# A change to a kernel

A Trainium2 kernel in raw Bass. Each change is traced through the code before it is run; then its result is given, and at the end why.

## The inputs

From the reference program:

~~~python
D_MODEL = 1024
BATCH = 1
SEQ = 1024
DEPTH = 2
CHUNK = 64
N_A = DEPTH // 2
N_B = DEPTH - N_A
HEAD_DIM = 64
H_A = D_MODEL // HEAD_DIM
D_ATT = H_A * HEAD_DIM
Q_BLOCK = 128
H_B = D_MODEL // HEAD_DIM
KV_B = 4
GROUP_B = H_B // KV_B
WINDOW = 128
N_WIN_CHUNKS = WINDOW // CHUNK
D_FF = 2816
CONV_W = 3
EPS = 1e-6
NEG = -1e30
kernel_name = "yoco_fox_swa_sink_convffn_adaln"
_drawn_inputs = setup_inputs
def setup_inputs(seed: int = 0) -> dict:
    key = jax.random.key(seed)
    ks = jax.random.split(key, 24)
    D = D_MODEL
    nrm = jax.random.normal
    f32 = jnp.float32
    return {
        "x": nrm(ks[0], (BATCH, SEQ, D), f32),
        "c": nrm(ks[1], (BATCH, D), f32),
        "ada_w": nrm(ks[2], (DEPTH, D, 6 * D), f32) * (0.5 * D ** -0.5),
        "ada_b": nrm(ks[3], (DEPTH, 6 * D), f32) * 0.02,
        "norm1_g": 1.0 + 0.02 * nrm(ks[4], (DEPTH, D), f32),
        "norm2_g": 1.0 + 0.02 * nrm(ks[5], (DEPTH, D), f32),
        "a_w_in": nrm(ks[6], (N_A, D, 3 * D_ATT + H_A), f32) * D ** -0.5,
        "a_b_f": 2.0 + 0.5 * nrm(ks[7], (N_A, H_A), f32),
        "a_w_o": nrm(ks[8], (N_A, D_ATT, D), f32) * D_ATT ** -0.5,
        "kv_ada_w": nrm(ks[9], (D, 2 * D), f32) * (0.5 * D ** -0.5),
        "kv_ada_b": nrm(ks[10], (2 * D,), f32) * 0.02,
        "kv_norm_g": 1.0 + 0.02 * nrm(ks[11], (D,), f32),
        "kv_w": nrm(ks[12], (D, 2 * KV_B * HEAD_DIM), f32) * D ** -0.5,
        "b_w_q": nrm(ks[13], (N_B, D, H_B * HEAD_DIM), f32) * D ** -0.5,
        "b_sinks": nrm(ks[14], (N_B, H_B), f32),
        "b_w_o": nrm(ks[15], (N_B, H_B * HEAD_DIM, D), f32) * (H_B * HEAD_DIM) ** -0.5,
        "ffn_w_up": nrm(ks[16], (DEPTH, D, 2 * D_FF), f32) * D ** -0.5,
        "ffn_conv_w": nrm(ks[17], (DEPTH, CONV_W, 2 * D_FF), f32) * CONV_W ** -0.5,
        "ffn_conv_b": nrm(ks[18], (DEPTH, 2 * D_FF), f32) * 0.02,
        "ffn_w_down": nrm(ks[19], (DEPTH, D_FF, D), f32) * D_FF ** -0.5,
        "final_g": 1.0 + 0.02 * nrm(ks[20], (D,), f32),
    }
def setup_inputs(seed=0):
    import zlib
    import numpy as np
    out = dict(_drawn_inputs(seed))
    spreads = {}
    factors = {'norm1_g': 8.0,
     'norm2_g': 6.618,
     'kv_ada_b': 8.0,
     'kv_norm_g': 8.0,
     'b_sinks': 4.38,
     'ffn_conv_b': 7.198,
     'final_g': 2.937}
    for name, (base, spread) in spreads.items():
        noise = np.random.default_rng([zlib.crc32(name.encode()), seed]).standard_normal(out[name].shape)
        drawn = base * np.exp(spread * noise) if base else spread * noise
        out[name] = __import__('jax').numpy.asarray(drawn.astype(out[name].dtype))
    for name, factor in factors.items():
        out[name] = (out[name] * factor).astype(out[name].dtype)
    return out
~~~

## The kernel

This version passes the check below. Parts that the changes do not touch are left out, as marked.

~~~python
from contextlib import ExitStack
import numpy as np
import concourse.bass as bass
from concourse import mybir
F32 = mybir.dt.float32
F32R = mybir.dt.float32r
ALU = mybir.AluOpType
ACT = mybir.ActivationFunctionType
P = 128
D = 1024
S = 1024
HALF = 512
KT = D // P
HD = 64
NH = D // HD
# ... lines 16 to 19 left out
NG = 4
# ... lines 21 to 32 left out
SPL = 3
# ... lines 34 to 36 left out
G_N1, G_N2, G_KV, G_FIN = 0, 16, 32, 40
TASKS = [(0, kb) for kb in range(4)] + [(1, kb) for kb in range(8)]
NT = len(TASKS)
LAG = 3
# ... lines 41 to 68 stand in the diff
            ("A22", "T4", 2), ("S3", "T3", 3)]
T_AT = {"T1": 0, "T3": 1, "T2": 2, "T4": 3}
BLOCKS = 4 * NORMAL + 9 * (PAIRS - NORMAL) + 4
# ... lines 72 to 106 left out
def maxima_at(counts, at):
    a = sum(counts[:at])
    return range(a, a + counts[at])
def task_span(t):
    c, kb = TASKS[t]
    lo = max(kb * P, c * HALF)
    return lo, (c + 1) * HALF - lo
def qk_part(n):
    return (n % 2, n // 2) if n < 4 else (n % 4 // 2, n % 2)
def qk_pos(n):
# ... lines 117 to 134 stand in the diff
            stair, alibi, out_t):
    ctx = ExitStack()
    with ctx:
        base = (nc.sbuf_base + 63) // 64 * 64
        K_ = 1024
        def at(name, shape, dt, kb):
            return nc.alloc_sbuf_tensor_at(name, shape, dt, offset=base + int(kb * K_))
        def sem(name):
            return ctx.enter_context(nc.semaphore(name))
        H = at("H", [P, KT, 2, S], F32R, 0)
# ... lines 145 to 149 left out
        w_spl = at("w_spl", [P, SPL, 2, 1024], F32R, 104)
# ... lines 151 to 154 left out
        V = at("V", [P, KT, 2, 6, HD], F32R, 160)
# ... lines 156 to 234 left out
        def bank(i, lo=0, hi=HALF):
            return BK[i // 4][:, i % 4, lo:hi]
        def pair(i):
# ... lines 238 to 245 left out
        w_ready = sem("w_ready")
        w_used = sem("w_used")
# ... lines 248 to 278 left out
        qk_ps = sem("qk_ps")
        qk_hi = sem("qk_hi")
        qk_lo = sem("qk_lo")
        v_ps = sem("v_ps")
        v_hi = sem("v_hi")
        v_lo = sem("v_lo")
        m_ps = sem("m_ps")
        s_read = sem("s_read")
# ... lines 287 to 293 left out
        pv_ps = sem("pv_ps")
# ... lines 295 to 385 left out
        def _(sp):
            def load(pos, u, free):
                if free is not None:
                    sp.wait_ge(w_ready, free)
                sp.dma_start(w_raw[:, u % RAW, :], w_stream[pos]).then_inc(raw_in[u % RAW], 16)
# ... lines 391 to 396 left out
            for kt in range(KT):
                sp.dma_start(ada_raw0[:, kt], ada_t.rearrange("b p k -> p b k")[:, kt:kt + 9:8]).then_inc(ada0_in[kt], 16)
                if kt == 4:
                    load(2, 2, 1)
            def store_x(h):
                for j in range(4):
                    sp.wait_ge(dn_ev, 80 + 8 * h + 2 * j + 2)
                    sp.dma_start(dX.rearrange("k p s -> p k s")[:, 2 * j:2 * j + 2, half_of(h)],
                                 X[:, 2 * j:2 * j + 2, half_of(h)]).then_inc(x_out[h], 16)
            for pos in range(3, W_TILES):
                if pos in (W_KV + 2, W_KV + 3):
                    store_x(pos - W_KV - 2)
                if pos == W_KV + 3:
                    sp.dma_start(bias_s[:], alibi).then_inc(bias_in, 16)
# ... lines 411 to 417 stand in the diff
                layer = sum(pos - RAW >= w0 for w0 in W_FFN) - 1
                if layer >= 0 and pos - RAW < W_FFN[layer] + 3 * FT:
                    sp.wait_ge(b_ready, BLOCKS * layer + last_block_of(pos - RAW - W_FFN[layer]) + 1)
# ... lines 421 to 423 left out
            for h in range(2):
                for kt in range(KT):
                    sp.wait_ge(y_done, 8 * h + kt + 1)
                    sp.dma_start(out_t[kt, :, half_of(h)], Y[:, kt, half_of(h)]).then_inc(y_out, 16)
            sp.wait_ge(y_out, 16 * 16)
        @block.gpsimd
        def _(pool):
            def split(pos, u, raw_value, free):
                pool.wait_ge(raw_in[u % RAW], raw_value)
                if free is not None:
                    pool.wait_ge(w_used, free)
# ... lines 435 to 446 left out
                last.then_inc(w_ready, 1)
            def split_vg(pos):
# ... lines 449 to 454 left out
                last.then_inc(w_ready, 1)
# ... lines 456 to 459 left out
            pool.wait_ge(v_ps, 8)
            split(3, 3, 16 * 2, 1)
            split(4, 4, 16 * 3, 2)
            pool.wait_ge(w_ready, 5)
# ... lines 464 to 471 left out
            pool.memset(V[:, :, :, 1, :].bitcast(F32), 1.0).then_inc(rows_set, 1)
            pool.wait_ge(rows_set, 5)
            pool.memset(V[:, :, :, 4, :].bitcast(F32), 0.0).then_inc(rows_set, 1)
# ... lines 475 to 483 left out
            def ffn(layer):
# ... lines 485 to 497 left out
                for p in range(NORMAL):
                    halves = [(0, 0), (1, 0), (0, 1), (1, 1)] if p == 0 else [(0, 0), (0, 1), (1, 0), (1, 1)]
                    for i, (gv, half) in enumerate(halves):
                        b, t = 4 * p + i, 2 * p + gv
                        raw(t)
                        if b < 6:
                            pool.wait_ge(w_used, tile_order(w0) - SPL + b // 2 + 1)
# ... lines 505 to 543 left out
            def add_squares(n, m, h):
                pool.wait_ge(sq_done, SQ_0[n] + 8 * h + m + 1)
                first = ss[:, half_of(h)]
                if m == 1:
                    first = sq_at(n, 0, h)
# ... lines 549 to 570 left out
        def _(pe):
            def product(dst, stat, mov, ks=range(KT), release=0):
                for k in ks:
                    for a, b in ((0, 0), (0, 1), (1, 0)):
                        last = pe.matmul(dst, stat(k, a), mov(k, b), start=(k == 0 and a + b == 0),
                                         stop=(k == KT - 1 and a == 1))
                        if release:
                            last.then_inc(w_used, release)
                            release = 0
                return last
            def h_cols(lo, n):
                return lambda k, part: H[:, k, part, lo:lo + n]
            def w_tile(u):
                return lambda k, part: w_spl[:, u % SPL, part, k * P:k * P + P]
# ... lines 585 to 604 left out
            pe.wait_ge(w_ready, 2)
            pe.wait_ge(vg_in, 1)
            for k in range(KT):
                pe.wait_ge(h_lo, k + 1)
                for tt in range(8):
                    for a, b in ((0, 0), (0, 1), (1, 0)):
                        last = pe.matmul(bank(tt, 0, 272), H[:, k, a, tt * P:tt * P + P], wvg[:, k, b, :],
                                         start=(k == 0 and a + b == 0), stop=(k == KT - 1 and a == 1))
                        if k + tt + a + b == 0:
                            last.then_inc(w_used, 2)
                    if k == KT - 1:
                        last.then_inc(v_ps, 1)
# ... lines 617 to 624 stand in the diff
                        pe.wait_ge(v_lo, n + 1)
                    pe.wait_ge(w_ready, pos + 1)
                last = product(bank(4 + n if n < 4 else 6 + n % 2), w_tile(pos), h_cols(hh * HALF, HALF), [k],
                               release=release)
                if k == KT - 1:
                    last.then_inc(qk_ps, 1)
# ... lines 631 to 633 left out
            pe.wait_ge(v_lo, 8)
# ... lines 635 to 641 left out
            pe.wait_ge(z_v, 6)
            for i in range(8):
                last = pe.transpose(bank(i // 4, i % 4 * P, i % 4 * P + P)[0:16], negFT[:, i, :], id_f[:])
# ... lines 645 to 667 stand in the diff
                    pe.wait_ge(qk_lo, 4 + c // 2)
                if h and c in (0, 8):
                    pe.wait_ge(qk_lo, 8 if h == 1 else 2 * (4 * (h // 2) + (2 if c == 0 else 3)) + e + 1)
                if c == 0:
                    if h:
                        pe.wait_ge(m_rows, h)
                    else:
                        pe.wait_ge(z_v, 7)
                elif c == 1:
                    if h:
                        pe.wait_ge(s_read, NM * h)
                else:
                    pe.wait_ge(s_read, NM * h + c - 1)
                i, half = MAXIMA[c]
                k0 = half * HALF
                n = min(HALF, (i + 1) * P - k0)
                diagonal = half == i // 4
                last = pe.matmul(bank(c % 2, 0, n), QS[pp][:, e, i * P:i * P + P], KS[pp][:, e, k0:k0 + n],
                                 start=True, stop=True)
                if diagonal:
                    last = pe.matmul(bank(c % 2, n - P, n), id_r[:], mask_r[:], start=False, stop=True,
                                     skip_group_check=True)
                last.then_inc(m_ps, 1)
            def turn_max(h):
                pe.wait_ge(nm_done, 3 * h + 3)
                pe.transpose(bank(0, 0, P)[0:16], nmx[h % 2][:], id_f[:]).then_inc(mt_ps, 1)
            def score(g, T):
                h, t = 4 * g + T // NT, T % NT
                pp, e, n_task = h // 2 % 2, h % 2, 4 * NT * g + T
                c, kb = TASKS[t]
# ... lines 698 to 701 left out
                    pe.wait_ge(rows_set, 6)
                if n_task >= 2:
                    pe.wait_ge(p_exp, n_task - 1)
# ... lines 705 to 712 stand in the diff
                diagonal = kb >= 4 * c
                last = pe.matmul(bank(b, 0, n), KL[pp][:, e, kb * P:kb * P + P], QM[pp][:, e, lo:lo + n],
                                 start=False, stop=True)
# ... lines 716 to 719 left out
            def value(g, T):
                h, t = 4 * g + T // NT, T % NT
                hl, n_task = T // NT, 4 * NT * g + T
                c, kb = TASKS[t]
# ... lines 724 to 731 stand in the diff
                e = hl % 2
                high = V[:, kb, hl // 2, e:e + 2, :].rearrange("p a b -> p (a b)")
                low = V[:, kb, hl // 2, 3 + e:5 + e, :].rearrange("p a b -> p (a b)")
                slot = n_task % NP
                pe.matmul(dst, high, PH[slot][:, 0:n], start=(kb == 0), stop=False, skip_group_check=True)
                pe.matmul(dst, low, PH[slot][:, 0:n], start=False, stop=False, skip_group_check=True)
                pe.matmul(dst, high, PL[slot][:, 0:n], start=False, stop=(kb >= 4 * c),
                          skip_group_check=True).then_inc(pv_ps, 1)
            def out_step(layer, m, k, release=0):
                for hh in range(2):
                    last = product(bank(4 + 2 * ((m + 1) % 2) + hh), w_tile([W_OUT_A, W_OUT_B][layer] + m),
# ... lines 743 to 745 left out
            def out_first(layer, ks):
                for k in ks:
                    if k == 0:
                        pe.wait_ge(w_ready, tile_order([W_OUT_A, W_OUT_B][layer]) + 1)
                        if layer:
                            pe.wait_ge(qB_lo, 16)
                        else:
                            pe.wait_ge(qk_lo, 64)
                    pe.wait_ge(o_lo, 8 * layer + k + 1)
                    out_step(layer, 0, k, int(k == 0) * layer)
            for c in range(NM):
                maximum(0, c)
                if c < 4:
                    qk_step(3, 2 * c, int(c == 0))
                    qk_step(3, 2 * c + 1)
                else:
                    for i in (2 * c - 8, 2 * c - 7):
# ... lines 763 to 788 stand in the diff
                value(NG - 1, T)
            def out_tile(layer, m):
                pe.wait_ge(w_ready, tile_order([W_OUT_A, W_OUT_B][layer] + m) + 1)
# ... lines 792 to 795 left out
            def out_last(layer):
                for h in range(2):
                    for m in (LAST, LAST + 1):
                        if h == 0:
                            pe.wait_ge(w_ready, tile_order([W_OUT_A, W_OUT_B][layer] + m) + 1)
                            pe.wait_ge(wo_ev, 10 * layer + m - 1)
                        for k in range(KT):
                            last = product(bank(4 + 2 * ((m + 1) % 2) + h), w_tile([W_OUT_A, W_OUT_B][layer] + m),
# ... lines 804 to 808 left out
            def out_two(layer, ks):
                out_first(layer, ks)
                pe.wait_ge(w_ready, tile_order([W_OUT_A, W_OUT_B][layer] + 1) + 1)
                if layer:
                    pe.wait_ge(o_addB, 64)
                else:
                    pe.wait_ge(p_exp, NT * NH)
# ... lines 816 to 819 left out
            def ffn(layer):
# ... lines 821 to 834 left out
                def first_pair():
                    for h in range(2):
                        for k in range(KT):
# ... lines 838 to 840 left out
                            for gv in range(2):
                                for x, y in ((0, 0), (0, 1), (1, 0)):
# ... lines 843 to 846 left out
                                    if h + k + gv + x + y == 0:
                                        last.then_inc(w_used, 1)
# ... lines 849 to 942 left out
            pe.wait_ge(w_ready, tile_order(W_KV) + 1)
            for h in range(2):
                for kv, k in [(0, 0), (0, 1), (1, 0), (1, 1)] + [(i % 2, i // 2) for i in range(4, 2 * KT)]:
                    if kv == 0:
                        pe.wait_ge(h_lo, H_0[2] + 8 * h + k + 1)
                    if h + k == 0 and kv:
                        pe.wait_ge(w_ready, tile_order(W_KV + 1) + 1)
# ... lines 950 to 1041 left out
        def _(act):
# ... lines 1043 to 1047 left out
            def vg_high(pos):
                act.wait_ge(raw_in[pos], 16)
                nc.scalar.activation(wvg[:, 4 * pos:4 * pos + 4, 0, 0:256], w_raw[:, pos, :].rearrange("p (k n) -> p k n", n=256),
                                     ACT.Copy).then_inc(w_hi, 1)
# ... lines 1052 to 1074 left out
            def first_root():
                logs()
                act.wait_ge(sum_ps, 8)
                nc.scalar.activation(rstd[:], pair(0), ACT.Ln, bias=eps_s[:], scale=1.0 / D).then_inc(rt_done, 1)
# ... lines 1079 to 1086 left out
            def modulate(hn, used=None):
                sh = MODS[hn][2]
                for k in range(KT):
# ... lines 1090 to 1099 left out
                    nc.scalar.activation(H[:, k, 0], src, ACT.Identity, scale=a, bias=b).then_inc(h_hi, 1)
                    if hn == 0 and k == 5:
                        act.wait_ge(raw_in[0], 32)
                        nc.scalar.activation(w_spl[:, 2, 0], w_raw[:, 0], ACT.Copy).then_inc(w_hi, 1)
# ... lines 1104 to 1151 left out
            nc.scalar.activation(wvg[:, :, 0, 256:272], wf_raw[:], ACT.Copy).then_inc(const_r, 1)
            modulate(0)
            def load_negf(h):
                act.dma_start(negF[:, h % 2, :], dF[h:h + 1, :].partition_broadcast(P)[:, 0, :]
                              ).then_inc(nf_in[h % 2], 16)
# ... lines 1157 to 1163 left out
            def qk_high(n, e):
                pp, (is_k, hh) = n // 4 % 2, qk_part(n)
                act.wait_ge(qk_ps, n + 1)
                rows = bank(4 + n if n < 4 else 6 + n % 2)[64 * e:64 * e + 64]
                cols = slice(hh * HALF, hh * HALF + HALF)
                if is_k:
                    nc.scalar.activation(KS[pp][64:128, e, cols], rows, ACT.Copy)
                    nc.scalar.activation(KS[pp][0:64, e, cols], rows, ACT.Copy).then_inc(qk_hi, 1)
# ... lines 1172 to 1183 stand in the diff
                c, kb = TASKS[T % NT]
                n = task_span(T % NT)[1]
                act.wait_ge(s_ps, n_task + 1)
                if n_task >= NP:
                    act.wait_ge(pv_ps, n_task - NP + 1)
                nc.scalar.activation(PF[n_task % NP][:, 0:n], bank(4 + n_task % 2, 0, n), ACT.Exp,
                                     bias=negFT[:, kb, h:h + 1]).then_inc(p_exp, 1)
            def high_task(g, T):
                n_task = 4 * NT * g + T
                n = task_span(T % NT)[1]
                act.wait_ge(p_exp, n_task + 1)
                nc.scalar.activation(PH[n_task % NP][:, 0:n], PF[n_task % NP][:, 0:n], ACT.Copy).then_inc(p_hi, 1)
            def log_sums(chunk):
                h, c = chunk // 2, chunk % 2
                act.wait_ge(pv_ps, NT * h + 4 + 8 * c)
                if chunk >= 2:
                    act.wait_ge(o_add, chunk - 1)
                e = h % 2
                nc.scalar.activation(rec[64 * c:64 * c + 64, :], bank(2 + chunk % 2)[64 - 64 * e:128 - 64 * e],
                                     ACT.Ln).then_inc(o_ln, 1)
            def inverse_sums(chunk):
                c = chunk % 2
                act.wait_ge(o_ln, chunk + 1)
                nc.scalar.activation(rec[64 * c:64 * c + 64, :], rec[64 * c:64 * c + 64, :], ACT.Exp,
                                     scale=-1.0).then_inc(o_rec, 1)
            def send_head(h):
                act.wait_ge(o_add, 2 * (h + 1))
# ... lines 1211 to 1217 stand in the diff
                    if step == LAG + 2:
                        inverse_sums(chunk)
                    if step == LAG + 5 and chunk % 2 and chunk < 2 * 14:
                        send_head(chunk // 2)
            def load_x(j):
                act.dma_start(X[:, 2 * j:2 * j + 2], x_t.rearrange("k p s -> p k s")[
# ... lines 1224 to 1237 stand in the diff
            act.wait_ge(z_v, 7)
            act.dma_start(dF, nF16[:]).then_inc(f_out, 16)
            act.wait_ge(f_out, 16)
            load_negf(0)
            load_negf(1)
            for n in (2, 3, 4, 5):
# ... lines 1244 to 1257 stand in the diff
                    high_task(g, T)
                    for n in qk_done(g, T):
# ... lines 1260 to 1272 stand in the diff
                        if T == ADA_EARLY:
                            load_ada(0)
                        if T in X_EARLY:
# ... lines 1276 to 1280 left out
                        if T == CB_EARLY:
                            act.wait_ge(s_read, NM * (NH - 1))
                            act.dma_start(cbO[:], dC[0:1, :].partition_broadcast(P)[:, 0, :]).then_inc(cbo_in, 16)
            act.wait_ge(o_add, 31)
            nc.scalar.activation(H[:, 7, 0, 0:HALF], O_st[:, 0:HALF], ACT.Copy)
            log_sums(31)
            inverse_sums(31)
            act.wait_ge(o_add, 32)
            nc.scalar.activation(H[:, 7, 0, HALF:S], O_st[:, HALF:S], ACT.Copy).then_inc(o_hi, 1)
            act.wait_ge(pv_ps, NT * NH)
# ... lines 1291 to 1298 left out
            def ffn(layer):
                n0, d0 = BLOCKS * layer, 96 * layer
                def t_high(kk, which):
                    act.wait_ge(tt_f, 12 * layer + 3 * kk + (1 if which == 0 else 3))
                    nc.scalar.activation(TB[:, kk, 0, 2 * which:2 * which + 2, :], (T13, T24)[which][:],
                                         ACT.Copy).then_inc(tt_hi, 1)
                def block_high(p, i):
# ... lines 1306 to 1321 left out
                    nc.scalar.activation(block_at(layer, b, 0), src, ACT.Copy).then_inc(b_hi, 1)
# ... lines 1323 to 1327 left out
                def u_copy_of(p, i, dst, b, sums):
# ... lines 1329 to 1331 left out
                    nc.scalar.activation(dst[:], bank(b), ACT.Copy).then_inc(u_copy, 1)
# ... lines 1333 to 1343 left out
                def high(it, s):
# ... lines 1345 to 1349 left out
                    nc.scalar.activation(hid_at(it, s, 0), cV[:, s].rearrange("p (a b) -> p a b", a=2),
                                         ACT.Copy).then_inc(hid_hi, 1)
                def load_ada(p, i):
                    done, n, half, _ = ada_steps(p)
# ... lines 1354 to 1497 left out
            def pair_high(k):
                act.wait_ge(o_in[k], 16 * (2 if k < KT - 1 else 1))
                nc.scalar.activation(H[:, k, 0], Hf[:, k, 1], ACT.Copy).then_inc(o_hi, 1)
            for u in range(35):
                if 2 <= u <= 33:
# ... lines 1503 to 1506 left out
                    nc.scalar.activation(PTB[v % 2][:, 0], bank(2 + v % 2), ACT.Copy).then_inc(ptB_hi, 1)
                if u >= 7 and u % 4 == 3:
                    send_pair(u // 4 - 1)
                if u >= 3:
                    v = u - 3
                    act.wait_ge(pvB_ps, v + 1)
                    for e in range(2):
# ... lines 1514 to 1516 left out
                        nc.scalar.activation(O_tmpB[64 * e:64 * e + 64], src[:, :, e, :], ACT.Copy).then_inc(o_tmpB, 1)
# ... lines 1518 to 1553 left out
        def _(dve):
            V_ = nc.vector
            def add_squares(n, m, h=None):
                half = slice(0, S) if h is None else half_of(h)
                if h is None:
                    first, src = sq[:, 0], sq[:, m % 2]
# ... lines 1560 to 1565 left out
                if m > 1:
                    dve.wait_ge(ss_done, added)
                    first = ss[:, half]
                V_.tensor_tensor(ss[:, half], first, src, ALU.add).then_inc(ss_done, 1)
# ... lines 1570 to 1577 left out
            def low(hn, k):
                dve.wait_ge(h_hi, H_0[hn] + k + 1)
                V_.tensor_tensor(H[:, k, 1], hf[:, k % 2], H[:, k, 0].bitcast(F32), ALU.subtract).then_inc(h_lo, 1)
# ... lines 1581 to 1590 left out
            def half_low(hn, k, h):
                dve.wait_ge(h_hi, H_0[hn] + 8 * h + k + 1)
                V_.tensor_tensor(H[:, k, 1, half_of(h)], hf_at(hn, k, h), H[:, k, 0, half_of(h)].bitcast(F32),
                                 ALU.subtract).then_inc(h_lo, 1)
# ... lines 1595 to 1626 left out
            V_.tensor_tensor(wvg[:, :, 1, 256:272], wf_raw[:], wvg[:, :, 0, 256:272].bitcast(F32),
                             ALU.subtract).then_inc(vg_in, 1)
# ... lines 1629 to 1634 left out
                    first_mods(k + AHEAD)
                if k:
                    low(0, k)
            dve.wait_ge(const_in, 16 * 3)
# ... lines 1639 to 1664 stand in the diff
                rows = bank(4 + n if n < 4 else 6 + n % 2)[64 * e:64 * e + 64]
                cols = slice(hh * HALF, hh * HALF + HALF)
                if is_k:
                    V_.tensor_tensor(KL[pp][0:64, e, cols], rows, KS[pp][0:64, e, cols].bitcast(F32),
                                     ALU.subtract).then_inc(qk_lo, 1)
                else:
                    V_.scalar_tensor_tensor(QS[pp][64:128, e, cols], rows, QSCALE, QS[pp][0:64, e, cols].bitcast(F32),
                                            ALU.mult, ALU.subtract).then_inc(qk_lo, 1)
            def row_max(h, c):
                i, half = MAXIMA[c]
                k0 = half * HALF
                n = min(HALF, (i + 1) * P - k0)
                dve.wait_ge(m_ps, NM * h + c + 1)
                if c == 0:
                    dve.wait_ge(nf_in[h % 2], 16 * (h // 2 + 1))
                V_.tensor_tensor_reduce(bank(c % 2, 0, n), bank(c % 2, 0, n), negF[:, h % 2, k0:k0 + n], 1.0, NEG,
                                        ALU.add, ALU.max, mx[h % 2][:, i + 4 * half:i + 4 * half + 1]
                                        ).then_inc(s_read, 1)
            def negate_max(h):
                m, nm = mx[h % 2], nmx[h % 2]
                dve.wait_ge(s_read, NM * h + NM)
                V_.tensor_tensor(m[:, 4:8], m[:, 4:8], m[:, 8:12], ALU.max).then_inc(nm_done, 1)
                dve.wait_ge(nm_done, 3 * h + 1)
                V_.tensor_scalar(nm[:, 0:8].bitcast(F32R), m[:, 0:8], -1.0, None, ALU.mult).then_inc(nm_done, 1)
                dve.wait_ge(nm_done, 3 * h + 2)
                V_.scalar_tensor_tensor(nm[:, 8:16], m[:, 0:8], -1.0, nm[:, 0:8], ALU.mult,
                                        ALU.subtract).then_inc(nm_done, 1)
            def max_rows(h):
                dve.wait_ge(mt_ps, h + 1)
                V_.tensor_tensor(QM[h // 2 % 2][64:80, h % 2, :].rearrange("p (i q) -> p i q", i=8),
                                 bank(0, 0, P)[0:16][:, None, :].to_broadcast([16, 8, P]),
                                 sel[0:16, :, None].to_broadcast([16, 8, P]), ALU.mult).then_inc(m_rows, 1)
            def low_task(g, T):
                n_task = 4 * NT * g + T
                n = task_span(T % NT)[1]
                dve.wait_ge(p_hi, n_task + 1)
                V_.tensor_tensor(PL[n_task % NP][:, 0:n], PF[n_task % NP][:, 0:n], PH[n_task % NP][:, 0:n].bitcast(F32),
                                 ALU.subtract).then_inc(p_lo, 1)
            def normalize(chunk):
                h, c = chunk // 2, chunk % 2
                e = h % 2
                dve.wait_ge(o_rec, chunk + 1)
                if c == 0 and h >= 2:
                    dve.wait_ge(o_out[e], 16 * (h // 2))
# ... lines 1709 to 1715 stand in the diff
                dve.wait_ge(adao_in[m % 2], 16 * (m // 2 + 1))
                if m == 0:
                    dve.wait_ge(cbo_in, 16)
                for i in rows or range(3 + (m < G2_EARLY)):
                    mod_row(ada_raw_o[m % 2][:, i], cbO[:], M_G1 + KT * i + m)
            def o_low(k):
                dve.wait_ge(o_hi, k + 1)
                V_.tensor_tensor(H[:, k, 1], Hf[:, k, 1], H[:, k, 0].bitcast(F32), ALU.subtract).then_inc(o_lo, 1)
# ... lines 1724 to 1734 left out
            for c in range(NM):
                row_max(0, c)
                if c == 5:
                    qk_low(3, 0)
                    qk_low(3, 1)
            negate_max(0)
            max_rows(0)
            for n in (4, 5):
# ... lines 1743 to 1766 stand in the diff
                            negate_max(4 * g + hl + 1)
                        if t == 10:
                            max_rows(4 * g + hl + 1)
                    behind(g, T)
                    for n in qk_done(g, T - 1) if T else []:
# ... lines 1772 to 1779 stand in the diff
                        mods_of_tile(0, [ROWS_EARLY.index(T)])
            low_task(NG - 1, 4 * NT - 1)
            normalize(31)
            dve.wait_ge(o_hi, 8)
            V_.tensor_tensor(H[:, 7, 1], O_st[:], H[:, 7, 0].bitcast(F32), ALU.subtract).then_inc(o_lo, 1)
            def out_proj(layer):
                n, hn = 1 + 2 * layer, [1, 4][layer]
                gc = M_G1 + M_L1 * layer
                def residual(m, h=None):
# ... lines 1789 to 1791 left out
                    V_.scalar_tensor_tensor(X[:, m, half], pair(b) if h is None else bank(b + h), mods[:, gc + m:gc + m + 1],
# ... lines 1793 to 1829 left out
            def ffn(layer):
                d0, gc = 96 * layer, M_G2 + M_L1 * layer
                def t_sums(kk):
# ... lines 1833 to 1835 left out
                    V_.tensor_tensor(T13[:], TBf[:, kk, 0, 1:4:2, :], TBf[:, kk, 0, 0:2, :], ALU.subtract).then_inc(tt_f, 1)
                    dve.wait_ge(tt_f, f + 1)
                    V_.tensor_tensor(T24[:, 0], TBf[:, kk, 0, 3, :], T13[:, 0], ALU.subtract).then_inc(tt_f, 1)
                    dve.wait_ge(tt_f, f + 2)
                    V_.tensor_tensor(T24[:, 1], T24[:, 0], TBf[:, kk, 0, 2, :], ALU.subtract).then_inc(tt_f, 1)
                    for i, t in enumerate((T13, T24)):
                        dve.wait_ge(tt_hi, 8 * layer + 2 * kk + i + 1)
                        V_.tensor_tensor(TB[:, kk, 1, 2 * i:2 * i + 2, :], t[:], TB[:, kk, 0, 2 * i:2 * i + 2, :].bitcast(F32),
                                         ALU.subtract).then_inc(tt_lo, 1)
# ... lines 1845 to 1857 left out
                def low_part(it, s):
                    dve.wait_ge(hid_hi, FT * layer + 2 * it + s + 1)
                    V_.tensor_tensor(hid_at(it, s, 1), cV[:, s].rearrange("p (a b) -> p a b", a=2),
                                     hid_at(it, s, 0).bitcast(F32), ALU.subtract).then_inc(hid_lo, 1)
# ... lines 1862 to 1884 left out
                def mod_half(p, i):
                    done, n, half, first = ada_steps(p)
# ... lines 1887 to 1980 left out
            for b in range(4):
                dve.wait_ge(kb_hi, 4 + b + 1)
                V_.tensor_tensor(VB[:, 2 * b:2 * b + 2, :, 1, :],
                                 bank(4 + b).rearrange("p (t h d) -> p t h d", t=2, h=4),
                                 VB[:, 2 * b:2 * b + 2, :, 0, :].bitcast(F32), ALU.subtract).then_inc(kb_lo, 1)
# ... lines 1986 to 1998 left out
            def pair_low(k):
                dve.wait_ge(o_hi, 8 + k + 1)
                V_.tensor_tensor(H[:, k, 1], Hf[:, k, 1], H[:, k, 0].bitcast(F32), ALU.subtract).then_inc(o_lo, 1)
            for u in range(35):
# ... lines 2003 to 2020 left out
                if 2 <= u <= 33:
                    v = u - 2
                    dve.wait_ge(ptB_hi, v + 1)
                    V_.tensor_tensor(PTB[v % 2][:, 1], bank(2 + v % 2), PTB[v % 2][:, 0].bitcast(F32),
                                     ALU.subtract).then_inc(ptB_lo, 1)
# ... lines 2026 to 2059 left out
def layout(i):
    f = np.float32
    a = {k: np.asarray(v) for k, v in i.items()}
    def stationary(w, m):
        return w[:, m * P:m * P + P].reshape(KT, P, P).transpose(1, 0, 2).reshape(P, 1024)
    def moving(w, n0):
        t = w[:, n0:n0 + 256].reshape(2, 4, P, 256).transpose(0, 2, 1, 3).reshape(2, P, 1024)
        return [t[0], t[1]]
# ... lines 2068 to 2077 stand in the diff
        ups = lambda j: [stationary(up, j), stationary(up, FT + j)]
        half = lambda it, h: np.concatenate([dn[(2 * it + s) * P:(2 * it + s + 1) * P, HALF * h:HALF * h + HALF]
                                             for s in range(2)], axis=1)
        out = []
        for p in range(PAIRS):
            out += ups(p)
            if p >= NORMAL:
                out.append(half((p - NORMAL) // 2, p % 2))
        return out + [half(FT // 2 - 1, 0), half(FT // 2 - 1, 1)]
    tiles += ffn(0)
    tiles += [stationary(a["kv_w"], m) for m in range(2)] + moving(a["kv_w"], KV * HD)
    tiles += [stationary(a["b_w_q"][0], m) for m in range(8)]
    tiles += [stationary(a["b_w_o"][0], m) for m in range(8)]
    tiles += ffn(1)
# ... lines 2092 to 2111 left out
def kernel(**inputs):
# ... lines 2113 to 2117 left out
    for name in INPUTS:
        v = np.ascontiguousarray(laid[name])
        arrays[f"in_{name}"] = v
        args.append(nc.dram_tensor(f"in_{name}", v.shape, mybir.dt.from_np(v.dtype), kind="ExternalInput").ap())
    args.append(nc.dram_tensor("out_0", (KT, P, S), F32, kind="ExternalOutput").ap())
# ... lines 2123 to 2125 left out
~~~

## The check

Each version is built for the chip and then run in the instruction-level simulator with its race detector on. The run must end, and the outputs must be finite and agree with the reference within bounds. A version can fail by a data race, a semaphore race, a deadlock, NaN or inf, wrong values, a read of memory that it has not written, or a refusal by the build. The simulator fills memory that was never written with NaN and refuses most reads of bytes that still belong to an earlier tile.

## Change 1, to the kernel above

~~~diff
--- before.py
+++ after.py
@@ -41,28 +41,24 @@
 NP = 4
 MAXIMA = [(i, 0) for i in range(8)] + [(i, 1) for i in range(4, 8)]
 NM = len(MAXIMA)
-MAX_V = [0, 0, 0, 3, 3, 3, 3, 0]
-MAX_K = (1, 4, 7)
 MAX_T = [[2, 1, 1, 1, 1, 1, 1, 2, 2, 0, 0, 0], [0, 0, 2, 1, 2, 1, 2, 1, 2, 1, 0, 0]]
-MAX_T.append(MAX_T[0])
-V_EARLY = 3
-V_TASK = 4 * NT - V_EARLY
+MAX_T += MAX_T
 PREFACE = 16
-FILL_1 = [2] * 16
-FILL_1_FIRST = [2] * 8
-FILL_2 = [0] * (2 * NT) + [1, 1, 1, 1, 1, 2] * 2 + [3, 2, 2, 2] * 2
+FILL = [2] * 8 + [3, 2, 3, 2, 3, 3]
+FILL_FIRST = [2] * 8
+V_TASK = 2 * NT - KT
 PAIR_LOADS = {27: (0, 1, 2), 28: (3, 4), 30: (5,), 33: (6,)}
 PAIR_SPLITS = {28: (0,), 29: (1,), 30: (2,), 31: (3,), 32: (4,), 33: (5,)}
 OUT_BESIDE = {30: (0,), 31: (1,), 32: (2,), 33: (3,), 34: (4, 5)}
 PAIRS_BEHIND = [6, 7]
 OUT_BEHIND = [6]
-HEADS_SPLITS = {22: 0, 24: 1, 26: 2, 28: 3, 30: 4, 32: 5, 42: 6}
+HEADS_SPLITS = {26: 0, 27: 1, 29: 2, 31: 3, 33: 4, 35: 5, 42: 6}
 LOAD_6 = 34
 X_EARLY = {28: 0, 30: 1}
 ADA_EARLY = 27
 CB_EARLY = 34
 ROWS_EARLY = (38, 40, 43, 45)
-OUT_A_BESIDE = {25: (0,), 28: (1,), 31: (2,), 34: (3,), 37: (4,), 40: (5,), 44: (6,)}
+OUT_A_BESIDE = {28: (0,), 30: (1,), 32: (2,), 34: (3,), 37: (4,), 40: (5,), 44: (6,)}
 PAIRS = FT
 NORMAL = 2
 PRODUCTS = [("A11", "B11", 3), ("A12", "B21", 0), ("S1", "T1", 1), ("S2", "T2", 3), ("S4", "B22", 1),
@@ -117,18 +113,17 @@
     pair = n // 4
     if pair == 0:
         return 2 + n % 2
-    return 6 * (pair // 2) + 4 * (pair % 2) + n % 4 // 2
+    return 3 * pair + (pair == 1) + n % 4 // 2
 def qk_steps(g, T):
-    if T < 2 * NT:
-        fill, done, first = (FILL_1, 0, 8 * g + 4) if g else (FILL_1_FIRST, PREFACE, 4)
-    elif g < NG - 1:
-        fill, done, first = FILL_2, 0, 8 * g + 8
-    else:
+    r, t = 2 * g + T // (2 * NT) + 1, T % (2 * NT)
+    fill, done = (FILL, 0) if r > 1 else (FILL_FIRST, PREFACE)
+    if 2 * r >= NH or t >= len(fill):
         return []
-    if T >= len(fill):
-        return []
-    a = done + sum(fill[:T])
-    return [(first + i // KT, i % KT) for i in range(a, a + fill[T])]
+    a = done + sum(fill[:t])
+    return [(4 * r + i // KT, i % KT) for i in range(a, a + fill[t])]
+def v_beside(g, T):
+    q, t = divmod(4 * NT * g + T, 2 * NT)
+    return [(q + 1, t - V_TASK)] if t >= V_TASK and 1 <= q < NH // 2 - 1 else []
 def qk_done(g, T):
     return [n for n, k in (qk_steps(g, T - 1) if T else []) if k == KT - 1]
 def program(nc, x_t, c_row, ada_t, mod_b, gains, w_stream, w_f, b_f, sinks, conv, ident, mask,
@@ -411,7 +406,7 @@
                 if pos == W_OUT_A + 4:
                     for pr in range(KT - 2):
                         if pr == 0:
-                            sp.wait_ge(qk_ps, 8 * NG)
+                            sp.wait_ge(v_ps, 8 * (NH // 2 - 1))
                         for e in range(2):
                             sp.wait_ge(o_out[e], 16 * (pr + 1))
                         sp.dma_start(Hf[:, pr, 1], dO[pr]).then_inc(o_in[pr], 16)
@@ -617,8 +612,8 @@
             def qk_step(n, k, release=0):
                 pos, hh = qk_pos(n), qk_part(n)[1]
                 if k == 0:
-                    if n >= 8 and n % 8 in (4, 5):
-                        pe.wait_ge(v_lo, 8 * (n // 8) + 7 + n % 2)
+                    if n >= 12 and n % 4 < 2:
+                        pe.wait_ge(v_lo, 8 * (n // 4 - 2) + 7 + n % 2)
                     if n >= 4:
                         pe.wait_ge(qk_lo, 2 * (n - 1))
                     else:
@@ -645,23 +640,15 @@
             last.then_inc(f_ps, 1)
             for k in range(KT):
                 qk_step(2, k)
-            def v_step(g, tt, between=True):
+            def v_step(r, tt):
                 if tt == 0:
-                    pe.wait_ge(w_ready, 6 * g + 4)
+                    pe.wait_ge(w_ready, 3 * r + 3)
                 if tt < 2:
-                    pe.wait_ge(qk_lo, 2 * (8 * g + 3 + tt))
+                    pe.wait_ge(qk_lo, 2 * (4 * r + 3 + tt))
                 else:
-                    pe.wait_ge(v_lo, 8 * g + tt - 1)
-                maxima = list(maxima_at(MAX_V, tt)) if between else []
-                for k in range(KT):
-                    last = product(bank(6 + tt % 2, 0, 256), lambda k, a: H[:, k, a, tt * P:tt * P + P],
-                                   lambda k, b: w_spl[:, 2 - k // 4 * 2, b, (k % 4) * 256:(k % 4) * 256 + 256], [k])
-                    if k == KT - 1:
-                        last.then_inc(v_ps, 1)
-                    if maxima and k in MAX_K:
-                        maximum(4 * g, maxima.pop(0))
-                    if between and tt == 7 and k == 2:
-                        turn_max(4 * g)
+                    pe.wait_ge(v_lo, 8 * (r - 1) + tt - 1)
+                product(bank(6 + tt % 2, 0, P), lambda k, a: H[:, k, a, tt * P:tt * P + P], w_tile(3 * r + 2)
+                        ).then_inc(v_ps, 1)
             def maximum(h, c):
                 pp, e = h // 2 % 2, h % 2
                 if h == 0 and c % 4 == 0:
@@ -705,8 +692,8 @@
                 b = 4 + n_task % 2
                 first = pe.matmul(bank(b, 0, n), KS[pp][:, e, kb * P:kb * P + P], QS[pp][:, e, lo:lo + n],
                                   start=True, stop=False)
-                if T == 0:
-                    first.then_inc(w_used, 2 if g else 1)
+                if T % (2 * NT) == 0 and g + T != 2 * NT:
+                    first.then_inc(w_used, 1)
                 for p in qk_done(g, T):
                     if p % 2:
                         first.then_inc(w_used, 1)
@@ -724,8 +711,8 @@
                 lo, n = task_span(t)
                 chunk = 2 * h + c
                 pe.wait_ge(p_lo, n_task + 1)
-                if T < NT:
-                    pe.wait_ge(v_lo, 8 * g + kb + 1 if g else 8)
+                if hl % 2 == 0:
+                    pe.wait_ge(v_lo, 8 * (h // 2 - 1) + kb + 1 if h >= 4 else 8)
                 if kb == 0 and chunk >= 2:
                     pe.wait_ge(o_add, chunk - 1)
                 dst = bank(2 + chunk % 2, lo - c * HALF, HALF)
@@ -763,26 +750,24 @@
                         qk_step(4 + i // KT, i % KT, int(i == 0))
             turn_max(0)
             for g in range(NG):
-                for tt in range(V_EARLY, 8) if g else ():
-                    v_step(g, tt)
-                    if tt < V_EARLY + LAG:
-                        value(g - 1, 4 * NT - LAG + tt - V_EARLY)
                 for T in range(4 * NT):
                     hl, t = T // NT, T % NT
                     score(g, T)
                     if T >= LAG:
                         value(g, T - LAG)
-                    maxima = list(maxima_at(MAX_T[hl], t)) if hl < 3 else []
+                    elif g:
+                        value(g - 1, 4 * NT - LAG + T)
+                    maxima = list(maxima_at(MAX_T[hl], t)) if 4 * g + hl + 1 < NH else []
                     steps = qk_steps(g, T)
                     while maxima or steps:
                         if maxima:
                             maximum(4 * g + hl + 1, maxima.pop(0))
                         if steps:
                             qk_step(*steps.pop(0))
-                    if hl < 3 and t == 10:
+                    for r, tt in v_beside(g, T):
+                        v_step(r, tt)
+                    if 4 * g + hl + 1 < NH and t == 10:
                         turn_max(4 * g + hl + 1)
-                    if g < NG - 1 and T >= V_TASK:
-                        v_step(g + 1, T - V_TASK, False)
                     if g == NG - 1:
                         out_first(0, OUT_A_BESIDE.get(T, ()))
             for T in range(4 * NT - LAG, 4 * NT):
@@ -1172,12 +1157,15 @@
                 else:
                     nc.scalar.activation(QM[pp][0:64, e, cols], rows, ACT.Copy, scale=QSCALE)
                     nc.scalar.activation(QS[pp][0:64, e, cols], rows, ACT.Copy, scale=QSCALE).then_inc(qk_hi, 1)
-            def v_high(g, j):
-                b, tt = (6 + j % 2, j) if g else ((4 + j) % 8, (4 + j) % 8)
-                act.wait_ge(v_ps, 8 * g + (j if g else tt) + 1)
-                if g:
-                    act.wait_ge(pv_ps, 4 * NT * g - 7 + j)
-                nc.scalar.activation(V[:, tt, :, 0:3:2, :], bank(b, 0, 256).rearrange("p (a e d) -> p a e d", a=2, e=2),
+            def first_v_high(j):
+                tt = (4 + j) % 8
+                act.wait_ge(v_ps, tt + 1)
+                nc.scalar.activation(V[:, tt, :, 0:3:2, :], bank(tt, 0, 256).rearrange("p (a e d) -> p a e d", a=2, e=2),
+                                     ACT.Copy).then_inc(v_hi, 1)
+            def v_high(r, tt):
+                act.wait_ge(v_ps, 8 * (r - 1) + tt + 1)
+                act.wait_ge(pv_ps, 2 * NT * (r - 1))
+                nc.scalar.activation(V[:, tt, r % 2, 0:3:2, :], bank(6 + tt % 2, 0, P).rearrange("p (e d) -> p e d", e=2),
                                      ACT.Copy).then_inc(v_hi, 1)
             def exp_task(g, T):
                 h, n_task = 4 * g + T // NT, 4 * NT * g + T
@@ -1211,7 +1199,7 @@
                 e = h % 2
                 act.dma_start(dO[h // 2, 64 * e:64 * e + 64, :], O_st[64 * e:64 * e + 64, :]).then_inc(o_out[e], 16)
             def behind(g, T):
-                for chunk in range(8 * g, 8 * g + 7):
+                for chunk in range(8 * g - (g > 0), 8 * g + 7):
                     step = T - NT * (chunk // 2 - 4 * g) - 3 - 8 * (chunk % 2)
                     if step == LAG + 1:
                         log_sums(chunk)
@@ -1224,14 +1212,14 @@
                     :, 2 * j:2 * j + 2]).then_inc(x_in[j], 16)
             act.wait_ge(c_out, 16)
             act.wait_ge(z_v, 2)
-            v_high(0, 0)
-            v_high(0, 1)
+            first_v_high(0)
+            first_v_high(1)
             act.wait_ge(z_v, 3)
             nc.scalar.activation(ze[:], za[:], ACT.Exp, scale=-1.0).then_inc(z_a, 1)
             act.wait_ge(z_a, 1)
             nc.scalar.activation(zl[:], ze[:], ACT.Ln, bias=one_s[:]).then_inc(z_a, 1)
             for j in range(2, 8):
-                v_high(0, j)
+                first_v_high(j)
             for n in range(2):
                 qk_high(n, 0)
                 qk_high(n, 1)
@@ -1244,14 +1232,6 @@
                 qk_high(n, 0)
                 qk_high(n, 1)
             for g in range(NG):
-                for tt in range(V_EARLY, 8) if g else ():
-                    if tt == V_EARLY:
-                        v_high(g, tt - 1)
-                    v_high(g, tt)
-                    if tt in (5, 6):
-                        (log_sums, inverse_sums)[tt - 5](8 * g - 1)
-                    if tt == 7:
-                        send_head(4 * g - 1)
                 for T in range(4 * NT):
                     hl, t = T // NT, T % NT
                     exp_task(g, T)
@@ -1260,13 +1240,13 @@
                         qk_high(n, 0)
                     for n in qk_done(g, T - 1) if T else []:
                         qk_high(n, 1)
-                    if g < NG - 1 and T > V_TASK:
-                        v_high(g + 1, T - V_TASK - 1)
+                    for r, tt in v_beside(g, T - 1):
+                        v_high(r, tt)
                     behind(g, T)
-                    if T == 1 and 4 * g + 2 < NH:
-                        act.wait_ge(s_read, NM * (4 * g + 1))
-                        load_negf(4 * g + 2)
-                    if t == 10 and hl < 3 and 4 * g + hl + 3 < NH:
+                    if T == 1 and g == 0:
+                        act.wait_ge(s_read, NM)
+                        load_negf(2)
+                    if t == 10 and 4 * g + hl + 3 < NH:
                         act.wait_ge(s_read, NM * (4 * g + hl + 2))
                         load_negf(4 * g + hl + 3)
                     if g == NG - 1:
@@ -1639,26 +1619,30 @@
             V_.tensor_tensor(sel[0:16, :], id_f[0:16, 0:8], id_f[0:16, 8:16], ALU.add)
             for b in range(2):
                 V_.memset(QM[b][64:128].bitcast(F32), 0.0)
-            def v_low(g, j):
-                b, tt = (6 + j % 2, j) if g else ((4 + j) % 8, (4 + j) % 8)
-                dve.wait_ge(v_hi, 8 * g + j + 1)
-                V_.tensor_tensor(V[:, tt, :, 3:6:2, :], bank(b, 0, 256).rearrange("p (a e d) -> p a e d", a=2, e=2),
+            def first_v_low(j):
+                tt = (4 + j) % 8
+                dve.wait_ge(v_hi, j + 1)
+                V_.tensor_tensor(V[:, tt, :, 3:6:2, :], bank(tt, 0, 256).rearrange("p (a e d) -> p a e d", a=2, e=2),
                                  V[:, tt, :, 0:3:2, :].bitcast(F32), ALU.subtract).then_inc(v_lo, 1)
+            def v_low(r, tt):
+                dve.wait_ge(v_hi, 8 * (r - 1) + tt + 1)
+                V_.tensor_tensor(V[:, tt, r % 2, 3:6:2, :], bank(6 + tt % 2, 0, P).rearrange("p (e d) -> p e d", e=2),
+                                 V[:, tt, r % 2, 0:3:2, :].bitcast(F32), ALU.subtract).then_inc(v_lo, 1)
             dve.wait_ge(v_ps, 8)
             for b in range(2):
                 V_.tensor_tensor(zb[:, 4 * b:4 * b + 4, :], BK[b][:, :, 256:272],
                                  bf_s[:, None, :].to_broadcast([P, 4, 16]), ALU.add).then_inc(z_v, 1)
             dve.wait_ge(z_v, 2)
             V_.scalar_tensor_tensor(za[:], zb[:], -1.0, zb[:], ALU.mult, ALU.max).then_inc(z_v, 1)
-            v_low(0, 0)
-            v_low(0, 1)
+            first_v_low(0)
+            first_v_low(1)
             dve.wait_ge(z_v, 3)
             V_.tensor_scalar(zb[:], zb[:], 0.0, None, ALU.min).then_inc(z_v, 1)
             dve.wait_ge(z_v, 4)
             dve.wait_ge(z_a, 2)
             V_.tensor_tensor(lf[:], zb[:], zl[:], ALU.subtract).then_inc(z_v, 1)
             for j in range(2, 8):
-                v_low(0, j)
+                first_v_low(j)
             def qk_low(n, e):
                 pp, (is_k, hh) = n // 4 % 2, qk_part(n)
                 dve.wait_ge(qk_hi, 2 * n + e + 1)
@@ -1709,7 +1693,7 @@
                 V_.tensor_tensor(O_st[64 * e:64 * e + 64, c * HALF:c * HALF + HALF], bank(2 + chunk % 2)[64 * e:64 * e + 64],
                                  rec[64 * c:64 * c + 64, :], ALU.mult).then_inc(o_add, 1)
             def behind(g, T):
-                for chunk in range(8 * g, 8 * g + 7):
+                for chunk in range(8 * g - (g > 0), 8 * g + 7):
                     if T - NT * (chunk // 2 - 4 * g) - 3 - 8 * (chunk % 2) == LAG + 3:
                         normalize(chunk)
             def mods_of_tile(m, rows=None):
@@ -1743,24 +1727,13 @@
                 qk_low(n, 0)
                 qk_low(n, 1)
             for g in range(NG):
-                for tt in range(V_EARLY, 8) if g else ():
-                    if tt == V_EARLY:
-                        low_task(g - 1, 4 * NT - 1)
-                        v_low(g, tt - 1)
-                    for c in maxima_at(MAX_V, tt):
-                        row_max(4 * g, c)
-                    if tt == 6:
-                        negate_max(4 * g)
-                    if tt == 7:
-                        max_rows(4 * g)
-                    v_low(g, tt)
-                    if tt == 6:
-                        normalize(8 * g - 1)
                 for T in range(4 * NT):
                     hl, t = T // NT, T % NT
                     if T:
                         low_task(g, T - 1)
-                    if hl < 3:
+                    elif g:
+                        low_task(g - 1, 4 * NT - 1)
+                    if 4 * g + hl + 1 < NH:
                         for c in maxima_at(MAX_T[hl], t):
                             row_max(4 * g + hl + 1, c)
                         if t == 8 + hl % 2:
@@ -1772,8 +1745,8 @@
                         qk_low(n, 0)
                     for n in qk_done(g, T - 2) if T > 1 else []:
                         qk_low(n, 1)
-                    if g < NG - 1 and T > V_TASK:
-                        v_low(g + 1, T - V_TASK - 1)
+                    for r, tt in v_beside(g, T - 1):
+                        v_low(r, tt)
                     if g == NG - 1 and T in HEADS_SPLITS:
                         o_low(HEADS_SPLITS[T])
                     if g == NG - 1 and T in ROWS_EARLY:
@@ -2068,10 +2041,9 @@
     w_in = a["a_w_in"][0]
     wq, wk, wv = w_in[:, 0:D], w_in[:, D:2 * D], w_in[:, 2 * D:3 * D]
     tiles = []
-    for g in range(NG):
-        pair = [stationary(wq, 2 * g), stationary(wk, 2 * g)]
-        tiles += pair + moving(wv, 256 * g) if g else moving(wv, 0) + pair
-        tiles += [stationary(wq, 2 * g + 1), stationary(wk, 2 * g + 1)]
+    tiles += moving(wv, 0)
+    for r in range(NH // 2):
+        tiles += [stationary(w, r) for w in ((wq, wk, wv) if r > 1 else (wq, wk))]
     tiles += [stationary(a["a_w_o"][0], m) for m in range(8)]
     def ffn(l):
         up, dn = a["ffn_w_up"][l], a["ffn_w_down"][l]
~~~

### Trace

**Step 1. The hunks.**
- Constants: `MAX_V`, `MAX_K`, `V_EARLY` and `FILL_1/2` go. `MAX_T` gets four rows, `FILL` and `FILL_FIRST` arrive, and `V_TASK = 16`. `HEADS_SPLITS` and `OUT_A_BESIDE` move later.
- `qk_pos`, `qk_steps`, `v_beside`: tile positions and the schedule go per pair of heads.
- SP: the `Hf` loads wait on `v_ps` 56 instead of `qk_ps` 32.
- PE: `qk_step` gets new `v_lo` counts. `v_step(r, tt)` writes 128 columns of bank 6 or 7. `w_used`, the `v_lo` wait in `value`, and the main loop change.
- ACT: `first_v_high`, `v_high(r, tt)`, `behind`, `load_negf`.
- DVE: the mirror of these, with `low_task` and `row_max` crossing groups.
- `layout`: w_stream order.

**Step 2. Do tile positions match the layout?** The stream holds two wv tiles (0, 1), pair 0 q,k at 2,3, pair 1 at 4,5, then q,k,v for r = 2..7. The total is 2 + 4 + 18 = 24, the old 4 × 6. `3 * pair + (pair == 1) + n % 4 // 2` gives 4,5 for pair 1, 6,7 for pair 2, and 21,22 for pair 7. V is at 3r+2: 8 for r = 2, 23 for r = 7. `pe.wait_ge(w_ready, 3 * r + 3)` is that position plus one. The stationary layout puts input rows on partitions and 128 output columns at k*P, so `w_tile(3 * r + 2)` as the moving operand gives tokens × the pair's 128 V columns. It is the same F32R SBUF type as before. Positions agree.

**Step 3. Does w_used stay in tile order?** The first V phase gives 2. `qk_step(3, …)` at c = 0 makes 3, the start of n = 4 makes 4, and score (0,0) makes 5 for tile 4. p = 7 makes 6. The exclusion `g + T != 2 * NT` removes only (0,24), where no V tile was used. Then p = 9 makes 7, p = 11 makes 8, and score (1,0) makes 9 for V tile 8. Each later pair adds two plus one; (3,24) is the last and brings 24. Every release follows the tile's last reader on the in-order PE. The pool loop that consumes these counts is left out, but order and total are unchanged.

**Step 4. Fill counts.** `FILL` sums to 16 + 16 = 32, four n of eight steps. n = 8 ends at t = 3, n = 9 at t = 7, n = 10 at t = 10, n = 11 at t = 13. For r = 1 the sum is 16 after `PREFACE` 16, so n = 6, 7. At g = 3, T ≥ 24, r = 8 returns an empty list. `MAX_T += MAX_T` gives four rows of 12 maxima each.

**Step 5. Can a maximum wait for an n issued later?** Head 4 starts at hl = 3, t = 2, T = 38. c = 0 needs `qk_lo` 21, which is n = 10, e = 0, issued by DVE at T = 36. c = 8 falls at T = 43 and needs 23, n = 11, issued by DVE at T = 39. Both come earlier. Bank 0 waits `m_rows` 4, set at T = 34. DVE negates at t = 9 after the last maximum and calls `max_rows` at t = 10, where PE turns. No cycle.

**Step 6. v_step, r = 2, T = 40..47.** tt = 0 waits `qk_lo` 22 (n = 10, bank 6). tt = 1 waits 24 (n = 11, bank 7), which DVE gives at T = 40. tt = 2 waits `v_lo` 9, the reader of tt = 0. tt = 7 waits 14, which DVE gives at T = 46 after `max_rows`; its `turn_max` is in PE's T = 46, before tt = 7. The last reader is issued at g = 1, T = 0: `v_beside(1, -1)` is divmod(47, 24) = (1, 23), hence (2, 7). `v_beside(0, -1)` has q = -1 and is empty. n = 12 waits `v_lo` 15 (tt = 6, bank 6) and n = 13 waits 16 (tt = 7, bank 7). For n = 8 no earlier V step exists there, and `qk_lo` 14 covers n = 6.

**Step 7. Is a live V slot overwritten?** `v_high` waits `pv_ps` 24(r-1), all values of pair r-2, the earlier owner of slot r%2. r = 7 waits 144 while PE is near task 160. `value` selects `hl // 2`, which equals r%2, and waits 8(r-1)+kb+1 for the even head. Its tasks reach kb = 7, so the odd head is covered. Planes 0, 2 and 3, 5 are written; constant planes 1 and 4 stay.

**Step 8. Group boundary.** Value (g-1, 45..47) runs at T = 0..2. DVE gives `low_task(g - 1, 47)` at T = 0, before PE's T = 2. Exp at T = 1 needs `pv_ps` 48g-2, which PE gives at T = 0. Chunk 8g-1 has step T+1: log at T = 3 after the value at T = 2, inverse at T = 4, normalize at T = 5, send at T = 7. Value of chunk 8g+1 starts at T = 7 and needs `o_add` 8g, from T = 5. Chunk 8g needs 8g-1, from T = 45 of the group before. These close.

**Step 9. negF.** Head 2 loads after `s_read` 12. Head 4g+hl+3 loads at t = 10 after head 4g+hl+1, the same parity, is read. Heads 3..15 each load once, and row maxima end at t ≤ 9.

**Step 10. H reuse and SP.** `v_ps` reaches 8 + 48 = 56 at g = 3, T = 23, behind every q/k step, so `Hf` is free. `raw_in[0]` reaching 32 for position 2 means two raw slots. Load 27 then needs about tile 25 split, whose slot tile 22 left at T = 14. SP therefore reaches the pos 28 loads before DVE's `o_low(0)` at T = 26 wants their data. Head 11 was sent at T = 7.

**Step 11. Banks 6 and 7 at the out projection.** `out_first` at T = 28 waits `qk_lo` 64, which does not cover V tt = 6, 7 of r = 7. The `v_lo` wait of value 25 asks only for 50. Is a bank still read? `pe.wait_ge(o_lo, … k + 1)` needs `o_low(0)`, issued by DVE at T = 26, after `v_low(7, 7)` at T = 24 on the same queue. The Trainium skill (PSUM page) calls the VectorE queue strict FIFO, and the increment fires on completion. The kernel already leans on such order: the first of the two K copies in `qk_high` carries no increment. `v_low` itself waited `v_hi`, covering ACT. Closed, though indirectly.

**Step 12. Weighing.** No count or bank disagrees on the printed lines. The riskiest new access is the out projection's first write to banks 6/7 after the last V step, closed by the `o_lo` wait behind `v_low(7, 7)`. What remains is the left-out pool loop and `score` waits, and whether a removed name survives there. The forecast is a pass.

Verdict before the run: it passes the check (chance of passing: 85 in 100).

### Result

The version passed the check.

## Why change 1 passed

A near version failed with a data race:

~~~text
RaceCondition: Single-core race (core 0)
WRITE(Hf_50) without proper synchronization with prior op READ(H_49) which is PE instruction #3162, but this WRITE is only synchronized with PE instructions through #3134. The current op is SDMA packets on HWDGE queue of SP (qSPDynamicHW) engines 0,1,2,3,4,5,6,7,8,9,10,11,12,13,14,15 (#40 on engine 0).
Prior Instruction I-7038 :  PE Matmult out=[dt.float32@bank1_set+1024:[[2048, 128], [1, 128]]] in=[dt.float32r@w_spl_55_set+4096:[[6144, 128], [1, 128]], dt.float32r@H_49_set+1024:[[16384, 128], [1, 128]]] start_tensor_calc=False stop_tensor_calc=False tile_size=(128, 128) tile_position=(0, 0) 
[cut]
~~~

From that version to this one:

~~~diff
--- before.py
+++ after.py
@@ -53,5 +53,5 @@
 PAIRS_BEHIND = [6, 7]
 OUT_BEHIND = [6]
-HEADS_SPLITS = {22: 0, 24: 1, 26: 2, 28: 3, 30: 4, 32: 5, 42: 6}
+HEADS_SPLITS = {26: 0, 27: 1, 29: 2, 31: 3, 33: 4, 35: 5, 42: 6}
 LOAD_6 = 34
 X_EARLY = {28: 0, 30: 1}
@@ -59,5 +59,5 @@
 CB_EARLY = 34
 ROWS_EARLY = (38, 40, 43, 45)
-OUT_A_BESIDE = {25: (0,), 28: (1,), 31: (2,), 34: (3,), 37: (4,), 40: (5,), 44: (6,)}
+OUT_A_BESIDE = {28: (0,), 30: (1,), 32: (2,), 34: (3,), 37: (4,), 40: (5,), 44: (6,)}
 PAIRS = FT
 NORMAL = 2
@@ -407,5 +407,5 @@
                     for pr in range(KT - 2):
                         if pr == 0:
-                            sp.wait_ge(qk_ps, 8 * NG)
+                            sp.wait_ge(v_ps, 8 * (NH // 2 - 1))
                         for e in range(2):
                             sp.wait_ge(o_out[e], 16 * (pr + 1))
~~~

In the kernel before the change each group's V steps came before its last q/k steps, so `sp.wait_ge(qk_ps, 8 * NG)` covered every PE read of `H` before `sp.dma_start(Hf[:, pr, 1], dO[pr])` overwrote it.
The new order reverses that for the last pair. n = 31 ends at g = 3, T = 13, which brings `qk_ps` to 32, while `v_step(7, 0)` to `v_step(7, 7)` run at T = 16 to 23.

The new wait is `v_ps` at 8 * 7 = 56: 8 from the first V phase and 48 from r = 2 to 7.

The near version kept the old wait. Its message names the pair: a write to `Hf_50` against the PE read `H_49_set+1024`, instruction #3162, with PE ordered only through #3134. Offset 1024 is k = 0, low part. `w_spl_55_set+4096` is slot 2, and the 128 output columns at +1024 of bank1 fit bank 6. That is a V step with tt = 0, most likely r = 7.

The two schedule tables move with the wait. `HEADS_SPLITS` at 22 would ask for `Hf` data before T = 23 could finish the V steps. On the printed lines that alone looks like a stall: `v_step(7, 7)` needs `v_lo` 54, which DVE gives at T = 22 ahead of `o_low(0)`. With the first split at 26, an out projection left at 25 would likely deadlock: PE would wait for `o_lo` before issuing the maximum of T = 26, which DVE's `row_max` at T = 26 needs ahead of `o_low(0)`. Neither was run. The rule comes from the message and the code: a DMA that overwrites aliased bytes which a compute engine reads needs a wait or an explicit drain covering their last reader.

On a chip. No chip run of this version is shown, and a pass in the simulator leaves that open.

The trace in hindsight. The forecast was right. Step 10 decided it: `v_ps` reaches 8 + 48 = 56 at g = 3, T = 23, after every q/k step and every V step, so the `Hf` loads are free to overwrite `H`. Step 11 adds the order on banks 6 and 7 through `o_lo`.
Step 3 is false in "Every release follows the tile's last reader": the first release of 2 sits on the first V matmul, `k + tt + a + b == 0`, with the rest of that phase still to read `wvg`.
Step 10's load order for positions 27 and 28 leaned on left-out pool and SP lines, and its two raw slots were inferred. The pass settles these doubts and the one about left-out waits in `score`, for the simulator only.

To carry over. When a change reorders the last readers of a buffer that a DMA later overwrites through an alias, recount which semaphore counts the new last reader, and check that consumers of the DMA's data are scheduled after it can run.
